# A change to a kernel

A Trainium2 kernel in Tile. Each change is traced through the code before it is run; then its result is given, and at the end why.

## The inputs

From the reference program:

~~~python
D_MODEL = 1024
BATCH = 1
SEQ = 128
DEPTH = 1
DEC_BATCH = 1
DEC_SEQ = 512
PAST_LEN = 128
GRID_W = 64
HEAD_DIM = 64
H_A = 8
H_B = 8
KV_B = 2
G_B = H_B // KV_B
W_A = H_A * HEAD_DIM
W_B = H_B * HEAD_DIM
KV_W_B = KV_B * HEAD_DIM
MIX_WIDTH = W_A + W_B
IN_WIDTH = 3 * W_A + W_B + 2 * KV_W_B
NA_ROWS = 8
NA_COLS = 16
SWA_WINDOW = 128
BLOCK = 128
D_FF = 2816
ROPE_THETA = 10000.0
EPS = 1e-6
NEG_INF = -1e30
kernel_name = 'hybrid_natten_swa_diffusion_step'
_first_inputs = setup_inputs
_narrow_inputs = setup_inputs
~~~

The reference program's inputs, by name, type and shape:

~~~text
x_prompt: float32 [1, 128, 1024]
x_sample: float32 [1, 512, 1024]
cache_a_k: float32 [1, 1, 128, 8, 64]
cache_a_v: float32 [1, 1, 128, 8, 64]
cache_b_k: float32 [1, 1, 128, 2, 64]
cache_b_v: float32 [1, 1, 128, 2, 64]
c: float32 [1, 1024]
c_ctx: float32 [1024]
w_mod: float32 [1, 1024, 6144]
b_mod: float32 [1, 6144]
g_mix_pre: float32 [1, 1024]
g_mix_post: float32 [1, 1024]
g_ffn_pre: float32 [1, 1024]
g_ffn_post: float32 [1, 1024]
w_in: float32 [1, 1024, 2304]
rpb_a: float32 [1, 8, 15, 31]
sink_b: float32 [1, 2, 4]
g_grp_a: float32 [1, 512]
g_grp_b: float32 [1, 512]
w_out: float32 [1, 1024, 1024]
w_up: float32 [1, 1024, 5632]
conv_w: float32 [1, 3, 5632]
conv_b: float32 [1, 5632]
w_down: float32 [1, 2816, 1024]
~~~

## The kernel

This version passes the check below. Parts that the changes do not touch are left out, as marked.

~~~python
from contextlib import ExitStack
import concourse.bass as bass
import concourse.tile as tile
from concourse import mybir
from concourse._compat import with_exitstack
from concourse.masks import make_identity
F32 = mybir.dt.float32
F32R = mybir.dt.float32r
ACTF = mybir.ActivationFunctionType
ALU = mybir.AluOpType
AX = mybir.AxisListType
D = 1024
KD = 8
T = 640
NP = 128
FF = 2816
NF = 22
EPS = 1e-6
NEG = -8e30
NU = 10
@with_exitstack
def trunk_kernel(
# ... lines 23 to 29 left out
):
    nc = tc.nc
    xp = x_prompt[0]
    xs = x_sample[0]
# ... lines 34 to 41 left out
    yp = y_prompt[0]
    ys = y_sample[0]
    wmod = w_mod[0]
    win = w_in[0]
    wout = w_out[0]
    wup = w_up[0]
    wdn = w_down[0]
    cp_ = ctx.enter_context(tc.tile_pool(name="const", bufs=1))
    up_ = ctx.enter_context(tc.tile_pool(name="u", bufs=NU))
    ws_ = ctx.enter_context(tc.tile_pool(name="ws", bufs=1))
    wr_ = ctx.enter_context(tc.tile_pool(name="wr", bufs=2))
    pp_ = ctx.enter_context(tc.tile_pool(name="p", bufs=6))
    fp_ = ctx.enter_context(tc.tile_pool(name="fp", bufs=2))
    qp_ = ctx.enter_context(tc.tile_pool(name="q", bufs=2))
    pt_ = ctx.enter_context(tc.tile_pool(name="pt", bufs=6))
    sm_ = ctx.enter_context(tc.tile_pool(name="sm", bufs=17))
    dr_ = ctx.enter_context(tc.tile_pool(name="dr", bufs=1, space=bass.MemoryType.DRAM))
    psg = ctx.enter_context(tc.tile_pool(name="psg", bufs=2, space=bass.MemoryType.PSUM))
    pss = ctx.enter_context(tc.tile_pool(name="pss", bufs=2, space=bass.MemoryType.PSUM))
    pst = ctx.enter_context(tc.tile_pool(name="pst", bufs=2, space=bass.MemoryType.PSUM))
    pso = ctx.enter_context(tc.tile_pool(name="pso", bufs=2, space=bass.MemoryType.PSUM))
    def const(shape, name, dt=F32):
        return cp_.tile(shape, dt, tag=name, name=name)
    def U(shape, name, dt=F32):
        return up_.tile(shape, dt, tag="u", name=name)
    wsn = [0]
    def WS(shape, name, i=None):
        if i is None:
            i = wsn[0] = 1 - wsn[0]
        return ws_.tile(shape, F32, tag=f"ws{i}", name=name)
    def PB(shape, name, dt=F32):
        return pp_.tile(shape, dt, tag="p", name=name)
    def FP(shape, name, dt=F32):
        return fp_.tile(shape, dt, tag="fp", name=name)
    def QT(shape, name, dt=F32):
        return qp_.tile(shape, dt, tag="q", name=name)
    def PT(shape, name, dt=F32):
        return pt_.tile(shape, dt, tag="pt", name=name)
    def SM(shape, name):
        return sm_.tile(shape, F32, tag="sm", name=name)
    PSB = {"g": psg, "s": pss, "t": pst, "o": pso}
    def PS(kind, name):
        return PSB[kind].tile([128, 512], F32, tag=kind, name=name)
    def f(ap):
        return ap.bitcast(F32)
    def act(out, in_, func=ACTF.Copy, **kw):
        return nc.scalar.activation(out=out, in_=in_, func=func, **kw)
    def tt(out, a, b, op, eng=None):
        return (eng or nc.vector).tensor_tensor(out=out, in0=a, in1=b, op=op)
    def ts(out, a, s1, s2, op0, op1=None, eng=None):
        e = eng or nc.vector
        if op1 is None:
            return e.tensor_scalar(out=out, in0=a, scalar1=s1, scalar2=None, op0=op0)
        return e.tensor_scalar(out=out, in0=a, scalar1=s1, scalar2=s2, op0=op0, op1=op1)
    def stt(out, a, s, b, op0, op1):
        return nc.vector.scalar_tensor_tensor(out=out, in0=a, scalar=s, in1=b, op0=op0, op1=op1)
    def split(hi, lo, src):
        act(hi, src)
        tt(lo, src, f(hi), ALU.subtract)
    def mm(out, l, r, start, stop, **kw):
        return nc.tensor.matmul(out, l, r, start=start, stop=stop, skip_group_check=True, **kw)
    def mm3(out, lh, ll, rh, rl, start, stop):
        mm(out, lh, rh, start, False)
        mm(out, lh, rl, False, False)
        mm(out, ll, rh, False, stop)
    ident = const([128, 128], "ident")
    sel = const([128, 2], "sel")
    T1 = const([128, 104], "T1")
    T2 = const([128, 176], "T2")
    cpad = const([128, KD, 32], "cpad")
    G1 = const([128, KD, 2], "G1")
    S1 = const([128, KD, 2], "S1")
    G2 = const([128, KD, 2], "G2")
    S2 = const([128, KD, 2], "S2")
    ones = const([128, 2], "ones")
    nhalf = const([128, 1], "nhalf")
    sink = const([128, 8], "sink")
    nsink = const([128, 8], "nsink")
    wmsk = const([128, 1152], "wmsk")
    rA = const([128, 5], "rA")
    rB = const([128, 5], "rB")
    ssA = const([128, 5], "ssA")
    ssB = const([128, 5], "ssB")
    W_MODT, W_C, W_CC, W_GM, W_GF, W_GA, W_GB, W_GMP, W_GFP = 0, 48, 56, 64, 72, 80, 84, 88, 96
    def rstd(ss, n, name):
        v = SM([128, 1], name + "v")
        ts(v, ss, 1.0 / n, EPS, ALU.mult, ALU.add, eng=nc.gpsimd)
        r = SM([128, 1], name + "r")
        tt(r, v, nhalf, ALU.pow, eng=nc.gpsimd)
        return r
    manual = ExitStack()
    manual.enter_context(tc.manual_schedule())
    make_identity(nc, ident)
    nc.vector.memset(ones, 1.0)
    nc.vector.memset(nhalf, -0.5)
    nc.vector.memset(ssA, 0.0)
    nc.vector.memset(ssB, 0.0)
    nc.vector.memset(cpad, 0.0)
    rp = FP([8, 15, 31], "rp")
    nc.scalar.dma_start(out=rp, in_=rpb_a[0])
    rows1 = FP([128, 128], "rows1")
    xp_ = [PT([128, 2, D], f"xs{t}") for t in range(3)]
    xt = [xp_[t // 2][:, t % 2, :] for t in range(5)]
    xsj = xs.rearrange("(r j c) d -> j r c d", r=8, j=8, c=8)
    for t in range(4):
        for jj in range(2):
            nc.sync.dma_start(out=xt[t][jj * 64:jj * 64 + 64, :], in_=xsj[2 * t + jj])
    nc.sync.dma_start(out=xt[4], in_=xp)
    for src, o, n in (
        (c_ctx.rearrange("(a b) -> a b", b=128), W_CC, 8),
        (c[0].rearrange("(a b) -> a b", b=128), W_C, 8),
        (b_mod[0].rearrange("(a b) -> a b", b=128), W_MODT, 48),
        (g_mix_pre[0].rearrange("(a b) -> a b", b=128), W_GM, 8),
        (g_ffn_pre[0].rearrange("(a b) -> a b", b=128), W_GF, 8),
        (g_grp_a[0].rearrange("(a b) -> a b", b=128), W_GA, 4),
        (g_mix_post[0].rearrange("(a b) -> a b", b=128), W_GMP, 8),
        (g_ffn_post[0].rearrange("(a b) -> a b", b=128), W_GFP, 8),
    ):
        nc.sync.dma_start(out=rows1[o:o + n, :], in_=src)
    for kv in range(2):
        nc.sync.dma_start(
# ... lines 163 to 168 left out
    PW = 48
# ... lines 170 to 173 left out
    def rev(ap, o, n):
        return bass.AP(tensor=ap.tensor, offset=ap.offset + 14 * 31 + o, ap=[list(ap.ap[0]), [-31, 15], [1, n]])
    ts(rpx[0][:, :, 15:31], rev(rp, 7, 16), 8.0, None, ALU.mult)
    ts(rpx[1][:, :, 8:39], rev(rp, 0, 31), 8.0, None, ALU.mult)
    scr = dr_.tile([2, 16, 120, PW], F32, name="scr")
    ftab = dr_.tile([2, 16, 120 * 32], F32, name="ftab")
    wm = {}
    vw = {}
    def load_wm(st):
        for i, o in enumerate((0, D)):
            t = U([128, KD, 256], f"wm{st}_{i}")
            nc.sync.dma_start(
                out=t, in_=wmod[:, o + st * 256:o + st * 256 + 256].rearrange("(k p) f -> p k f", p=128))
            wm[st, i] = t
    def load_vw(st):
        w = WS([128, 2, 512], "vw")
        nc.sync.dma_start(
            out=w, in_=win[st * 256:st * 256 + 256, 1024:1536].rearrange("(k p) f -> p k f", p=128))
        vw[st] = w
    def load_scr():
        for v in range(2):
            nc.sync.dma_start(
                out=scr[v].rearrange("q (h a) w -> h q (a w)", h=8),
                in_=rpx[v].rearrange("p a w -> p (a w)").unsqueeze(1).to_broadcast([8, 16, 720]),
            )
    def load_ftab():
        for v in range(2):
            sv = scr[v, 0]
            nc.sync.dma_start(
                out=ftab[v].rearrange("q (a k) -> q a k", k=32),
                in_=bass.AP(tensor=sv.tensor, offset=sv.offset + 15, ap=[[120 * PW - 1, 16], [PW, 120], [1, 32]]),
            )
    traw = {}
    def load_traw(h):
        traw[h] = t = PB([128, 2, 256], f"traw{h}")
        for v in range(2):
            for jj in range(2):
                fv = ftab[v]
                nc.sync.dma_start(
                    out=t[jj * 64:jj * 64 + 64, v, :],
                    in_=bass.AP(tensor=fv.tensor, offset=fv.offset + jj * 8 * 3840 + h * 480,
                                ap=[[32, 8], [3840, 8], [1, 256]]))
# ... lines 216 to 224 left out
    def x_norm(t):
        junk = wr_.tile([128, D], F32R, tag="wh", name="junk")
        ss = SM([128, 1], "ssx")
        act(junk, xt[t], ACTF.Square, accum_out=ss)
        r = rstd(ss, D, "rx")
        ts(xt[t], xt[t], r, None, ALU.mult)
    def x_trans(t):
        for kb in range(2):
            ps = PS("st"[kb], "pxs")
            for i in range(4):
                k = kb * 4 + i
                nc.tensor.transpose(ps[:, i * 128:i * 128 + 128], xt[t][:, k * 128:k * 128 + 128], ident)
            dst = xnT[kb][:, :, t * 128:t * 128 + 128]
            src = ps.rearrange("p (k t) -> p k t", k=4)
            if kb:
                nc.vector.tensor_copy(dst, src)
            else:
                act(dst, src)
    x_norm(0)
    x_norm(1)
    x_trans(0)
    x_norm(2)
    x_trans(1)
    ps = PS("o", "psr1")
    nc.tensor.transpose(ps[:, 0:104], rows1[0:104, :], ident[0:104, 0:104])
    nc.vector.tensor_copy(T1, ps[:, 0:104])
    x_norm(3)
    x_trans(2)
    x_norm(4)
    x_trans(3)
    for t_, o in ((0, W_CC), (1, W_C)):
        act(cpad[:, :, t_], T1[:, o:o + 8], ACTF.Silu)
    ts(nsink, sink, -1.0, None, ALU.mult, eng=nc.gpsimd)
    def ada_mm(ps_, chunks, c0, n):
        for k in range(KD):
            g = k % 4
            nc.tensor.matmul(
                ps_[32 * g:32 * g + 32, c0:c0 + n], cpad[:, k, :], chunks(k),
                start=(k < 4), stop=(k >= 4), tile_position=(0, 32 * g), skip_group_check=True,
            )
    def ada_sb(ps_):
        m = FP([128, 512], "m_sb")
        act(m, ps_)
        return m
    def ada_cols(m, lst, kind="g"):
        ps_ = PS(kind, "pscol")
        for i in range(4):
            nc.tensor.matmul(ps_[:, 2 * i:2 * i + 2], m[:, i * 128:i * 128 + 128], sel[:, 0:2], start=True, stop=True)
        for i0, n, Gt, St, k0, bcol, gcol in lst:
            pv = ps_[:, 2 * i0:2 * i0 + 2 * n].rearrange("p (k t) -> p k t", t=2)
# ... lines 275 to 285 left out
    hxH, hxL = hx[:, 0], hx[:, 1]
    def hh(k, lo, s):
        return (hL if lo else hH)[k // 4][:, k % 4, s]
    pv_ = [None] * 5
    vwt = {}
    VS = [slice(512, 640), None, slice(64, 192), slice(192, 320), slice(320, 448)]
    VO = (0, 2, 3, 4, 1)
    def ada1(st):
        ps = PS("o", "psada")
        for i in range(2):
            ada_mm(ps, lambda k, i=i: wm[st, i][:, k, :], 256 * i, 256)
        m = ada_sb(ps)
        ada_cols(m, [(0, 2, None, S1, 2 * st, 2 * st, 0), (2, 2, G1, None, 2 * st, 8 + 2 * st, W_GM)], "s")
    def vw_split(st):
        wh = wr_.tile([128, 2, 512], F32R, tag="wh", name="vwh")
        wl = wr_.tile([128, 2, 512], F32R, tag="wl", name="vwl")
        split(wh, wl, vw[st])
        vwt[st] = (wh, wl)
    def hidden(st):
        kb = st // 2
# ... lines 306 to 317 left out
    def va_mm(t, k):
        wh, wl = vwt[k // 2]
        l_ = (hxH[:, k, :], hxL[:, k, :]) if t == 1 else (hh(k, 0, VS[t]), hh(k, 1, VS[t]))
        mm3(pv_[t], l_[0], l_[1], wh[:, k % 2, :], wl[:, k % 2, :], k == 0, k == KD - 1)
    def va_k(k):
        if k == 0:
            for t, kd in zip(VO, "ggost"):
                pv_[t] = PS(kd, "psv")
        for t in VO:
            va_mm(t, k)
# ... lines 328 to 357 left out
        def perm(n, o, v, j0, nj, p0, p1):
            def run():
                b_ = traw[h][p0:p1, v, :]
                src = bass.AP(tensor=b_.tensor, offset=b_.offset + 7 * 32 + j0 * 8,
                              ap=[list(b_.ap[0]), [8, nj], [-32, 8], [1, 8]])
                dst = tb[p0:p1, o:o + nj * 64].rearrange("p (j r c) -> p j r c", r=8, c=8)
                e = perm_engs[n % len(perm_engs)]
                act(dst, src) if e is nc.scalar else e.tensor_copy(dst, src)
            return run
# ... lines 367 to 375 left out
    def wtile(src, f0):
        w = WS([128, KD, 128], "wst")
        nc.sync.dma_start(out=w, in_=src[:, f0:f0 + 128].rearrange("(k p) f -> p k f", p=128))
        wh = wr_.tile([128, KD, 128], F32R, tag="wh", name="wh")
        wl = wr_.tile([128, KD, 128], F32R, tag="wl", name="wl")
        split(wh, wl, w)
        return wh, wl
    class Stream:
        def __init__(self, srcs):
            self.srcs, self.w, self.s, self.nl, self.ns, self.nt = srcs, {}, {}, 0, 0, 0
        def load(self):
            if self.nl < len(self.srcs):
                w = self.w[self.nl] = WS([128, KD, 128], "wst", 0)
                for o, n, f0 in self.srcs[self.nl]:
                    nc.sync.dma_start(
                        out=w[:, :, o:o + n], in_=win[:, f0:f0 + n].rearrange("(k p) f -> p k f", p=128))
                self.nl += 1
        def split(self):
            if self.ns < len(self.srcs):
                wh = wr_.tile([128, KD, 128], F32R, tag="wh", name="wh")
                wl = wr_.tile([128, KD, 128], F32R, tag="wl", name="wl")
                split(wh, wl, self.w.pop(self.ns))
                self.s[self.ns] = (wh, wl)
                self.ns += 1
                self.load()
        def take(self):
            self.nt += 1
            return self.s.pop(self.nt - 1)
# ... lines 404 to 407 left out
    def splits(*parts):
        for h_, l_, s_ in parts:
            act(h_, s_)
        for h_, l_, s_ in parts:
            tt(l_, s_, f(h_), ALU.subtract)
    pend = []
    def flush():
        now, pend[:] = pend[:], []
        for fn in now:
            fn()
    def tgemm(w, ch):
        wh, wl = w
        ps_ = PS("g", "psg")
        s_ = slice(ch * 320, ch * 320 + 320)
        sd = side_gen(ps_[:, 320:450], m128)
# ... lines 423 to 432 left out
    RW = [slice(0, 64), slice(64, 128)]
    def scores(ps_, q, e, qs, kt, ks, W):
        r = RW[e]
        mm(ps_[:, 0:W], q[r, 0, qs], kt[r, 0, ks:ks + W], True, False)
        mm(ps_[:, 0:W], q[r, 0, qs], kt[r, 1, ks:ks + W], False, False)
        mm(ps_[:, 0:W], q[r, 1, qs], kt[r, 0, ks:ks + W], False, True)
    def k_ctx(kt, src, step, cnt):
        def dst(i):
            v = kt[:, i, :]
            return bass.AP(tensor=v.tensor, offset=v.offset, ap=[list(v.ap[0]), [step, cnt], [1, 128]])
        split(dst(0), dst(1), src.unsqueeze(1).to_broadcast([128, cnt, 128]))
    def prompt_k_out(kp, dst):
        pt = PS("t", "pst")
        nc.tensor.transpose(pt[:, 0:128], kp, ident)
        ko = FP([128, 128], "ko")
        nc.vector.tensor_copy(ko, pt[:, 0:128])
        nc.scalar.dma_start(out=dst, in_=ko)
    QK = {}
    def qk_gen(p):
# ... lines 452 to 463 left out
        QK[p] = (q, kt, vc)
        def part(o, src):
            n = src.shape[-1]
            return kt[:, 0, o:o + n], kt[:, 1, o:o + n], src
        w = stream.take()
        pt = PS("t", "pst")
# ... lines 470 to 475 left out
        def last():
            splits(part(704, ps3[:, 0:192]), part(1024, ps3[:, 192:320]))
            nc.vector.tensor_copy(cc[:, 2], ps3[:, 192:320])
            pend.append(lambda: prompt_k_out(cc[:, 2], nak[:, p * 128:p * 128 + 128]))
        pend.append(last)
    def soft1(ps_, W, tab, init):
        pb = PB([128, 512], "P")
        nm = SM([128, 1], "nm")
        nc.vector.tensor_tensor_reduce(
            out=pb[:, 0:W], in0=ps_[:, 0:W], in1=tab, scale=-0.125, scalar=init,
            op0=ALU.add, op1=ALU.min, accum_out=nm)
        sm = SM([128, 1], "smx")
        act(pb[:, 0:W], pb[:, 0:W], ACTF.Exp, scale=-1.0, bias=nm, accum_out=sm)
        return pb, nm, sm
    def soft2(pb, nm, sm, W, es, e):
        if es is not None:
            tt(sm, sm, es, ALU.add)
        rc = SM([128, 1], "rc")
        nc.vector.reciprocal(out=rc, in_=sm)
        ts(pb[:, 0:W], pb[:, 0:W], rc, None, ALU.mult, eng=nc.vector) if not e else act(pb[:, 0:W], pb[:, 0:W], scale=rc)
    def sink_exp(nm, hd):
        es = SM([128, 1], "es")
        act(es, sink[:, hd:hd + 1], ACTF.Exp, bias=nm)
        return es
    def pv_mm(ob, seq):
        c_, v, ph, pl = seq[0]
        mm(ob[:, c_], v, ph, True, False)
        for c2, v2, ph2, pl2 in seq[1:]:
            mm(ob[:, c2], v2, ph2, False, False)
            mm(ob[:, c2], v2, pl2, False, False)
        mm(ob[:, c_], v, pl, False, True)
    def o_sum(o, ob, e, N):
        s = RW[e]
        act(o[s, 0:N], ob[s])
        tt(o[s, 0:N], ob[RW[1 - e]], o[s, 0:N], ALU.add)
    def o_put(o, N, dH, dL, view, t0, ss):
        act(dH, view(o[:, 0:N]))
        tt(dL, view(o[:, 0:N]), f(dH), ALU.subtract)
        sqt = PB([128, 512], "sqt")
        act(jview(sqt) if view is jsrc else sqt[:, 0:N], view(o[:, 0:N]), ACTF.Square)
        nt = N // 128
        yield 0.22 * nt
        ps_ = PS("o", "psst")
        for t in range(nt):
            nc.tensor.matmul(ps_[:, 2 * t:2 * t + 2], sqt[:, t * 128:t * 128 + 128], ones, start=True, stop=True)
        yield 0.0
        tt(ss[:, t0:t0 + nt], ss[:, t0:t0 + nt], ps_[:, 0:2 * nt:2], ALU.add)
    KS = [(0, 320), (192, 384), (448, 384), (704, 320)]
    TS_ = [(576, 320), (320, 384), (192, 384), (0, 320)]
    TP = [(64, 192, 0), (0, 128, 256), (128, 256, 0), (0, 128, 192)]
    jview = lambda t: t.rearrange("p (r j c) -> p j r c", j=8, r=8)
    jsrc = lambda t: t.rearrange("p (j r c) -> p j r c", j=8, r=8)
    def natten_jobs(p):
# ... lines 529 to 557 left out
        def fin():
            vc = QK[p][2]
            o = PB([128, 512], "o32")
            for e in range(2):
                ob = PS("o", "psO")
                h = 2 * p + e
                V = lambda t: Vt[h // 4][:, t, h % 4, :, :].rearrange("p s d -> p (s d)")
                B = lambda a, b, n: tuple(x[:, a:b:n, :] for x in pts[e])
                pv_mm(ob, [
                    (slice(0, 512), vc[:, e, :, :].rearrange("p s d -> p (s d)"), *B(2, 12, 3)),
                    (slice(0, 256), V(2), *B(1, 4, 2)),
                    (slice(128, 384), V(3), *B(4, 7, 2)),
                    (slice(256, 512), V(4), *B(7, 10, 2)),
                    (slice(0, 128), V(1), *B(0, 1, 1)),
                    (slice(384, 512), V(1), *B(10, 11, 1)),
                ])
                yield 0.0 if e else 1.5
                o_sum(o, ob, e, 512)
            yield 0.0
            yield from o_put(o, 512, jview(oa[0][:, p, 128:640]), jview(oa[1][:, p, 128:640]), jsrc, 1, ssA)
        for i in range(4):
            for e in range(2):
                yield tile_job(i, e), (fin if (i, e) == (3, 1) else None)
    def prompt_job(qkt, ko, V, dst, ss, sk):
        t_ = []
        def job():
# ... lines 584 to 624 left out
        def fin():
            t = t_[0]
            ob = PS("o", "psO")
            for e in range(2):
                cs_ = slice(e * 128, e * 128 + 128)
                pv_mm(ob, [(cs_, V(e), t[:, 0, cs_], t[:, 1, cs_])])
            yield 0.0
            o = PB([128, 512], "o32")
            for e in range(2):
                o_sum(o, ob[:, e * 128:e * 128 + 128], e, 128)
            yield 0.0
            yield from o_put(o, 128, *dst(), lambda x: x, 0, ss)
        return job(), fin
    def stat(ss, dst):
        v = SM([128, 5], "stv")
        ts(v, ss, 1.0 / 512, EPS, ALU.mult, ALU.add, eng=nc.gpsimd)
        tt(dst, v, nhalf.to_broadcast([128, 5]), ALU.pow, eng=nc.gpsimd)
    m128 = T2[:, 0:128]
    sides = []
    def side_load(i=1):
        if sides and sides[0][1] is None:
            cb = sides[0][0]
            w = sides[0][1] = WS([128, KD, 128], "wms", i)
            nc.sync.dma_start(
                out=w, in_=wmod[:, cb * 128:cb * 128 + 128].rearrange("(k p) f -> p k f", p=128))
    def side_gen(ps_, m_, ahead=True):
        if not sides:
            return
        cb, w = sides.pop(0)
        what, k = cb // 8, cb % 8
        ada_mm(ps_, lambda k_: w[:, k_, :], 0, 128)
        yield 0.5
        act(m_, ps_[:, 0:128])
        if ahead:
            side_load()
        yield 0.0
        nc.tensor.matmul(ps_[:, 128:130], m_, sel[:, 0:2], start=True, stop=True, skip_group_check=True)
        yield 0.11
        bb = T1[:, cb:cb + 1].to_broadcast([128, 2])
        if what == 3:
            tt(S2[:, k, :], ps_[:, 128:130], bb, ALU.add)
        else:
            tmp = SM([128, 2], "gtmp")
            tt(tmp, ps_[:, 128:130], bb, ALU.add)
            if what == 4:
                ts(G2[:, k, :], tmp, 1.0, T1[:, W_GF + k:W_GF + k + 1], ALU.add, ALU.mult)
            else:
                gc = (W_GMP if what == 2 else W_GFP) + k
                ts((G1 if what == 2 else S1)[:, k, :], tmp, T1[:, gc:gc + 1], None, ALU.mult)
        yield 0.0
# ... lines 675 to 727 left out
    def vbt(t, kv):
        return (vb1 if t < 3 else vb2)[:, t % 3, kv, :]
    def put_vb(t, src):
        d = (vb1 if t < 3 else vb2)[:, t % 3, :, :].rearrange("p h (s d) -> p h s d", s=2)
        split(d[:, :, 0, :], d[:, :, 1, :], src.rearrange("p (h d) -> p h d", h=2))
    def rope(src, o, n, dH, dL):
        mask = [i ^ 16 for i in range(32)]
        rx = FP([128, 2, 320], "rx")
        x_, sh = rx[:, 0, 0:n], rx[:, 1, 0:n]
        tt(x_, src, cs[:, 0, o:o + n], ALU.mult)
        nc.vector.stream_shuffle(sh, src, mask)
        tt(sh, sh, cs[:, 1, o:o + n], ALU.mult)
        tt(x_, x_, sh, ALU.add)
        js = slice(o // 64, (o + n) // 64)
        split(jview(dH)[:, js], jview(dL)[:, js], x_.rearrange("p (j r c) -> p j r c", r=8, c=8))
# ... lines 743 to 760 left out
        pt = PS("t", "pstb")
        nc.tensor.transpose(pt[:, 0:128], ccb[:, 0], ident)
        def last():
            rope(p1[:, 0:192], 320, 192, dH, dL)
            split(kbt[:, 0, 768:896], kbt[:, 1, 768:896], p1[:, 192:320])
            nc.vector.tensor_copy(kbp, p1[:, 192:320])
            k_ctx(kbt, pt[:, 0:128], 640, 2)
            put_vb(5, ccb[:, 1])
            pend.append(lambda: prompt_k_out(kbp, nbk))
        pend.append(last)
    def vb_gen():
# ... lines 772 to 777 left out
        def a():
            act(vv[:, 5:8], p1[:, 0:192].rearrange("p (j r c) -> p j r c", j=3, r=8))
            act(vbT[:, 512:640], p1[:, 192:320])
            pend.append(b)
        def b():
            pt = PS("t", "pstb")
            for t in range(4):
                nc.tensor.transpose(pt[:, t * 128:t * 128 + 128], vbT[:, t * 128:t * 128 + 128], ident)
            pend.append(lambda: c_(pt))
        def c_(pt):
            for t in range(4):
                put_vb(1 + t, pt[:, t * 128:t * 128 + 128])
            pt2 = PS("t", "pstb")
            nc.tensor.transpose(pt2[:, 0:128], vbT[:, 512:640], ident)
            pend.append(lambda: d_(pt2))
        def d_(pt2):
            put_vb(0, pt2[:, 0:128])
            vbo = FP([128, 128], "vbo")
            nc.vector.tensor_copy(vbo, pt2[:, 0:128])
            nc.scalar.dma_start(out=nbv, in_=vbo)
        pend.append(a)
    QB = {}
    def qb_gen(g):
        q = QB[g] = QT([128, 2, T], f"qb{g}", F32R)
        w = stream.take()
        p0 = yield from tgemm(w, 0)
        dH, dL = q[:, 0, 0:512], q[:, 1, 0:512]
        pend.append(lambda: rope(p0[:, 0:320], 0, 320, dH, dL))
        p1 = yield from tgemm(w, 1)
        def last():
            rope(p1[:, 0:192], 320, 192, dH, dL)
            split(q[:, 0, 512:640], q[:, 1, 512:640], p1[:, 192:320])
        pend.append(last)
    KB = [(0, 384), (0, 512), (256, 512), (384, 384)]
    MO = [128, 512, 640, 0]
    TW = [(0, None, 1, 2), (0, 1, 2, 3), (3, 0, 1, 2), (2, 0, 1, None)]
    def window_jobs(g):
# ... lines 815 to 844 left out
        def fin():
            o = PB([128, 512], "o32")
            for kv in range(2):
                ob = PS("o", "psO")
                B = lambda a, b, n: tuple(x[:, a:b:n, :] for x in pts[kv])
                pv_mm(ob, [
                    (slice(0, 512), vbt(5, kv), *B(0, 16, 4)),
                    (slice(0, 256), vbt(1, kv), *B(2, 6, 3)),
                    (slice(0, 384), vbt(2, kv), *B(3, 10, 3)),
                    (slice(128, 512), vbt(3, kv), *B(7, 14, 3)),
                    (slice(256, 512), vbt(4, kv), *B(11, 15, 3)),
                ])
                yield 0.0 if kv else 1.7
                o_sum(o, ob, kv, 512)
            yield 0.0
            yield from o_put(o, 512, ob_[0][:, g, 128:640], ob_[1][:, g, 128:640], lambda x: x, 1, ssB)
# ... lines 861 to 863 left out
    def load_wo(grp, half, name):
        H = U([128, 4, 512], name + "H", F32R)
        L = U([128, 4, 512], name + "L", F32R)
# ... lines 867 to 883 left out
    Y = {}
    drained = []
    def wa_gen(half):
        H, L = load_wo(0, half, f"wa{half}")
# ... lines 888 to 905 left out
    def v_put(t):
        for i in range(2):
            src = pv_[t][:, i * 256:i * 256 + 256].rearrange("p (h d) -> p h d", d=64)
            split(Vt[i][:, t, :, 0, :], Vt[i][:, t, :, 1, :], src)
        if t == 0:
            vo = FP([128, 512], "vo")
            nc.vector.tensor_copy(vo, pv_[0])
            nc.scalar.dma_start(out=nav, in_=vo)
# ... lines 914 to 932 left out
    sides.extend([cb, None] for cb in list(range(24, 40)) + list(range(16, 24)))
    side_load()
    oa = [U([128, 4, T], f"oa{i}", F32R) for i in range(2)]
    ob_ = []
    def pre_natten(p):
        def run():
            fill_run(1e9)
            flush()
            if p < 3:
                fill.append((f"qk{p + 1}", qk_gen(p + 1)))
                for h in (2 * p + 2, 2 * p + 3):
                    bg.append(lambda h=h: load_traw(h))
                    bg.extend(tab_ops(h, (nc.gpsimd,)))
            else:
                fill.append(("kb", kb_gen()))
                fill.append(("vb", vb_gen()))
                fill.append(("qb0", qb_gen(0)))
        return run
    def pre_window(g):
        def run():
            fill_run(1e9)
            for _ in range(4 if g == 0 else 1):
                flush()
            if g == 0:
                ob_.extend(U([128, 4, T], f"ob{i}", F32R) for i in range(2))
            if g < 3:
                fill.append((f"qb{g + 1}", qb_gen(g + 1)))
            else:
                fill.append(("wa0", wa_gen(0)))
        return run
    slots = []
# ... lines 964 to 984 left out
    for sl in slots:
# ... lines 986 to 993 left out
    stat(ssB, rB)
    def load_gate(cols, name):
        gt = PT([128, 2, D], name)
        for t_ in range(2):
            for half in range(2):
                ps_ = PS("s", "psgt")
                for i in range(4):
                    nc.tensor.transpose(
                        ps_[:, i * 128:i * 128 + 128],
                        cols[:, half * 4 + i, t_:t_ + 1].to_broadcast([128, 128]), ident)
                o_ = gt[:, t_, half * 512:half * 512 + 512]
                if half:
                    act(o_, ps_)
                else:
                    nc.vector.tensor_copy(o_, ps_)
        return gt[:, 0], gt[:, 1]
    gg1 = load_gate(G1, "gga")
    wb = [load_wo(1, half, f"wb{half}") for half in range(2)]
    h2H = [U([128, 4, 644], f"h2H{i}", F32R) for i in range(2)]
    h2L = [U([128, 4, 644], f"h2L{i}", F32R) for i in range(2)]
    for h_ in h2H + h2L:
        for o, n in ((0, 1), (129, 2), (643, 1)):
            nc.vector.memset(f(h_[:, :, o:o + n]), 0.0)
    TO = [1, 131, 259, 387, 515]
    for t in range(5):
        sl = slice(t * 128, t * 128 + 128)
        ss2 = SM([128, 2], "ssy")
        for half in range(2):
            H, L = wb[half]
            ps_ = PS("g", "psyb")
            for k in range(4):
                mm3(ps_, ob_[0][:, k, sl], ob_[1][:, k, sl], H[:, k, :], L[:, k, :], k == 0, k == 3)
            yh = Y[t][:, half * 512:half * 512 + 512]
            stt(yh, ps_, rB[:, t:t + 1], yh, ALU.mult, ALU.add)
            jk = PB([128, 512], "jk")
            act(jk, yh, ACTF.Square, accum_out=ss2[:, half:half + 1])
        xr = WS([128, D], "xr")
        nc.scalar.dma_start(out=xr, in_=(xp if t == 0 else xs[(t - 1) * 128:t * 128, :]))
        ss = SM([128, 1], "ssyt")
        tt(ss, ss2[:, 0:1], ss2[:, 1:2], ALU.add, eng=nc.gpsimd)
        r = rstd(ss, D, "ry")
        stt(Y[t], Y[t], r, gg1[0 if t == 0 else 1], ALU.mult, ALU.mult)
        tt(Y[t], Y[t], xr, ALU.add)
        xn = PT([128, D], "xn")
        ssx = SM([128, 1], "ssx1")
        act(xn, Y[t], ACTF.Square, accum_out=ssx)
        r = rstd(ssx, D, "rx1")
        ts(xn, Y[t], r, None, ALU.mult)
        ty = 0 if t == 0 else 1
        for kb in range(2):
            pt = PS("t", "psh2")
            hf = PB([128, 512], "h2f")
            for kk in range(4):
                k = kb * 4 + kk
                nc.tensor.transpose(pt[:, kk * 128:kk * 128 + 128], xn[:, k * 128:k * 128 + 128], ident)
            for kk in range(4):
                k = kb * 4 + kk
                ks = slice(kk * 128, kk * 128 + 128)
                if kk % 2:
                    ts(hf[:, ks], pt[:, ks], G2[:, k, ty:ty + 1], S2[:, k, ty:ty + 1], ALU.mult, ALU.add)
                else:
                    act(hf[:, ks], pt[:, ks], ACTF.Identity, scale=G2[:, k, ty:ty + 1], bias=S2[:, k, ty:ty + 1])
            hv = hf.rearrange("p (k t) -> p k t", k=4)
            split(h2H[kb][:, :, TO[t]:TO[t] + 128], h2L[kb][:, :, TO[t]:TO[t] + 128], hv)
    for i in range(2):
        rows = PB([128, 128], "rows2")
        srcs = (conv_w[0, 0], conv_w[0, 1]) if i == 0 else (conv_w[0, 2], conv_b[0])
        for j in range(2):
            nc.scalar.dma_start(out=rows[j * 44:j * 44 + 44, :], in_=srcs[j].rearrange("(a b) -> a b", b=128))
        ps = PS("s", "psr2")
        nc.tensor.transpose(ps[:, 0:88], rows[0:88, :], ident[0:88, 0:88])
        nc.vector.tensor_copy(T2[:, i * 88:i * 88 + 88], ps[:, 0:88])
    CH = [(0, 322), (320, 324)]
    aT = []
    sides.extend([cb, None] for cb in range(40, 48))
    sd = iter(())
    for fi in range(NF):
        if fi == 6:
            gg2 = load_gate(S1, "ggb")
        if fi % 4 == 0:
            aT.append(U([128, 4, 642], f"aT{fi // 4}"))
        cv = []
        for gv in range(2):
            fo = gv * NF + fi
            wh, wl = wtile(wup, fo * 128)
            if gv == 0:
                cvp = PT([128, 2, 642], "cv")
            cvt = cvp[:, gv]
            w0, w1, w2, cb = (T2[:, i * 44 + fo:i * 44 + fo + 1] for i in range(4))
            for ch in range(2):
                c0, n = CH[ch]
                ps_ = PS("gsto"[(2 * fi + gv) % 4], "psu")
                if ch == 1 and sides:
                    side_load(None)
                    sd = side_gen(ps_[:, 324:454], PB([128, 128], "m2"), False)
                for k in range(KD):
                    if ch == 1 and k in (0, 3):
                        next(sd, None)
                    mm3(ps_[:, 0:n], wh[:, k, :], wl[:, k, :], h2H[k // 4][:, k % 4, c0:c0 + n],
                        h2L[k // 4][:, k % 4, c0:c0 + n], k == 0, k == KD - 1)
                if ch == 1:
                    next(sd, None)
                    next(sd, None)
                o_ = cvt[:, c0:c0 + n - 2]
                act(o_, ps_[:, 1:n - 1], ACTF.Identity, scale=w1, bias=cb)
                stt(o_, ps_[:, 0:n - 2], w0, o_, ALU.mult, ALU.add)
                stt(o_, ps_[:, 2:n], w2, o_, ALU.mult, ALU.add)
            cv.append(cvt)
        act(cv[0], cv[0], ACTF.Silu)
        tt(aT[fi // 4][:, fi % 4, :], cv[0], cv[1], ALU.mult)
    AO = [0, 130, 258, 386, 514]
    y0t = [PT([128, 4, 512], f"y0{i}") for i in range(2)]
    y0 = [y0t[t // 4][:, t % 4, :] for t in range(5)]
    kinds = [["g", "g", "s", "s", "t"], ["t", "o", "o", "g", "g"]]
    ssdc = const([128, 10], "ssdc")
    ssd = [[ssdc[:, half * 5 + t:half * 5 + t + 1] for t in range(5)] for half in range(2)]
    for half in range(2):
        fs = slice(half * 512, half * 512 + 512)
        pd = [PS(kinds[half][t], f"psd{half}{t}") for t in range(5)]
        ah = {}
        def down(t, wk, f0, j):
            aH, aL = ah[f0 // 4]
            i = f0 % 4
            sl = slice(AO[t], AO[t] + 128)
            mm3(pd[t], aH[:, i, sl], aL[:, i, sl], wk[0][:, j, :], wk[1][:, j, :], f0 == 0, f0 == NF - 1)
        def fin(t):
            if half == 0:
                nc.vector.tensor_copy(y0[t], pd[t])
                jk = PB([128, 512], "jk2")
                act(jk, pd[t], ACTF.Square, accum_out=ssd[0][t])
                return
            jk = PB([128, 512], "jk2")
            act(jk, pd[t], ACTF.Square, accum_out=ssd[1][t])
            ss = SM([128, 1], "ssdt")
            tt(ss, ssd[0][t], ssd[1][t], ALU.add, eng=nc.gpsimd)
            r = rstd(ss, D, "rd")
            g_ = gg2[0 if t == 0 else 1]
            stt(y0[t], y0[t], r, g_[:, 0:512], ALU.mult, ALU.mult)
            tt(Y[t][:, 0:512], y0[t], Y[t][:, 0:512], ALU.add)
            yb = PB([128, 512], "yb")
            stt(yb, pd[t], r, g_[:, 512:1024], ALU.mult, ALU.mult)
            tt(Y[t][:, 512:1024], yb, Y[t][:, 512:1024], ALU.add)
            nc.sync.dma_start(out=(yp if t == 0 else ys[(t - 1) * 128:t * 128, :]), in_=Y[t])
        wk = []
        for kk in range(11):
            w = WS([128, 2, 512], "wd")
            nc.sync.dma_start(
                out=w, in_=wdn[kk * 256:kk * 256 + 256, fs].rearrange("(k p) f -> p k f", p=128))
            wh = wr_.tile([128, 2, 512], F32R, tag="wh", name="wdh")
            wl = wr_.tile([128, 2, 512], F32R, tag="wl", name="wdl")
            split(wh, wl, w)
            wk.append((wh, wl))
            u, i2 = kk // 2, 2 * (kk % 2)
            if i2 == 0:
                ah[u] = (U([128, 4, 642], "aH", F32R), U([128, 4, 642], "aL", F32R))
            split(ah[u][0][:, i2:i2 + 2, :], ah[u][1][:, i2:i2 + 2, :], aT[u][:, i2:i2 + 2, :])
            if kk < 9:
                for j in range(2):
                    for t in range(5):
                        down(t, wk[kk], 2 * kk + j, j)
        for t in range(5):
            for kk in (9, 10):
                for j in range(2):
                    down(t, wk[kk], 2 * kk + j, j)
            fin(t)
def _consts():
# ... lines 1160 to 1177 left out
    L = np.where(k >= q, 0.0, NEG).astype(np.float32)
    H = np.where(k <= q, 0.0, NEG).astype(np.float32)
    Z = np.zeros((128, 128), np.float32)
# ... lines 1181 to 1187 left out
_INS = ['x_prompt', 'x_sample', 'cache_a_k', 'cache_a_v', 'cache_b_k', 'cache_b_v', 'c', 'c_ctx', 'w_mod', 'b_mod',
        'g_mix_pre', 'g_mix_post', 'g_ffn_pre', 'g_ffn_post', 'w_in', 'rpb_a', 'sink_b', 'g_grp_a', 'g_grp_b',
        'w_out', 'w_up', 'conv_w', 'conv_b', 'w_down']
_CONST = ['rope_cs', 'wmask_c', 'sel_c']
_OUTS = [((1, 128, 1024), 'float32'), ((1, 512, 1024), 'float32'), ((1, 1, 128, 8, 64), 'float32'),
         ((1, 1, 128, 8, 64), 'float32'), ((1, 1, 128, 2, 64), 'float32'), ((1, 1, 128, 2, 64), 'float32')]
def kernel(**inputs):
# ... lines 1195 to 1202 left out
    for name in _INS + _CONST:
        a = _np.ascontiguousarray(consts[name] if name in consts else inputs[name])
        arrays[f"in_{name}_dram"] = a
        args.append(nc.dram_tensor(f"in_{name}_dram", a.shape, _mybir.dt.from_np(a.dtype), kind="ExternalInput").ap())
    for i, (shape, dtype) in enumerate(_OUTS):
        dt = _mybir.dt.from_np(_np.dtype(dtype))
        args.append(nc.dram_tensor(f"out_{i}_dram", shape, dt, kind="ExternalOutput").ap())
# ... lines 1210 to 1214 left out
~~~

## The check

Each version is built for the chip and then run in the instruction-level simulator with its race detector on. The run must end, and the outputs must be finite and agree with the reference within bounds. A version can fail by a data race, a semaphore race, a deadlock, NaN or inf, wrong values, a read of memory that it has not written, or a refusal by the build. The simulator fills memory that was never written with NaN and refuses most reads of bytes that still belong to an earlier tile. Tile gives a tile its slot at its first write; tiles of one tag take their slots in the order in which the code first writes them, while other ready work may be reordered; a deadlock over slots is found when the kernel is built. The race detector takes semaphore waits and drains, with what follows from them, as order. Queue order serves between TensorE's matmuls and transposes, except in the row-tile case below; on another engine it does not order a compute instruction's write after an earlier compute instruction's read, whatever the distance. It also counts as data races, when nothing orders them, two engines on one PSUM bank and 32-partition quadrant, reads included; two matmuls from different row tiles of one tiling mode into one bank and quadrant; and two Pool instructions in which different Q7 cores both read or both write the same 16 partitions, the cores being counted from each operand's start partition. A wait on an engine's compute instruction covers its earlier compute instructions. Most reads of SBUF or PSUM bytes last written under another tensor's name are refused, padding included.

## Change 1, to the kernel above

~~~diff
--- before.py
+++ after.py
@@ -113,8 +113,8 @@
     S1 = const([128, KD, 2], "S1")
     G2 = const([128, KD, 2], "G2")
     S2 = const([128, KD, 2], "S2")
-    ones = const([128, 2], "ones")
-    nhalf = const([128, 1], "nhalf")
+    cst = const([128, 4], "cst")
+    ones, nhalf, zero = cst[:, 0:2], cst[:, 2:3], cst[:, 3:4]
     sink = const([128, 8], "sink")
     nsink = const([128, 8], "nsink")
     wmsk = const([128, 1152], "wmsk")
@@ -135,6 +135,7 @@
     nc.vector.memset(ones, 1.0)
     nc.vector.memset(nhalf, -0.5)
     nc.vector.memset(ssA, 0.0)
+    nc.vector.memset(zero, 0.0)
     nc.vector.memset(ssB, 0.0)
     nc.vector.memset(cpad, 0.0)
     rp = FP([8, 15, 31], "rp")
@@ -248,6 +249,8 @@
     ps = PS("o", "psr1")
     nc.tensor.transpose(ps[:, 0:104], rows1[0:104, :], ident[0:104, 0:104])
     nc.vector.tensor_copy(T1, ps[:, 0:104])
+    for o, n in ((W_GF, 8), (W_GMP, 16)):
+        ts(T1[:, o:o + n], T1[:, o:o + n], D ** 0.5, None, ALU.mult, eng=nc.gpsimd)
     x_norm(3)
     x_trans(2)
     x_norm(4)
@@ -1015,92 +1018,261 @@
         for o, n in ((0, 1), (129, 2), (643, 1)):
             nc.vector.memset(f(h_[:, :, o:o + n]), 0.0)
     TO = [1, 131, 259, 387, 515]
-    for t in range(5):
-        sl = slice(t * 128, t * 128 + 128)
-        ss2 = SM([128, 2], "ssy")
-        for half in range(2):
-            H, L = wb[half]
-            ps_ = PS("g", "psyb")
-            for k in range(4):
-                mm3(ps_, ob_[0][:, k, sl], ob_[1][:, k, sl], H[:, k, :], L[:, k, :], k == 0, k == 3)
-            yh = Y[t][:, half * 512:half * 512 + 512]
-            stt(yh, ps_, rB[:, t:t + 1], yh, ALU.mult, ALU.add)
-            jk = PB([128, 512], "jk")
-            act(jk, yh, ACTF.Square, accum_out=ss2[:, half:half + 1])
-        xr = WS([128, D], "xr")
-        nc.scalar.dma_start(out=xr, in_=(xp if t == 0 else xs[(t - 1) * 128:t * 128, :]))
-        ss = SM([128, 1], "ssyt")
-        tt(ss, ss2[:, 0:1], ss2[:, 1:2], ALU.add, eng=nc.gpsimd)
-        r = rstd(ss, D, "ry")
-        stt(Y[t], Y[t], r, gg1[0 if t == 0 else 1], ALU.mult, ALU.mult)
-        tt(Y[t], Y[t], xr, ALU.add)
-        xn = PT([128, D], "xn")
-        ssx = SM([128, 1], "ssx1")
-        act(xn, Y[t], ACTF.Square, accum_out=ssx)
-        r = rstd(ssx, D, "rx1")
-        ts(xn, Y[t], r, None, ALU.mult)
-        ty = 0 if t == 0 else 1
-        for kb in range(2):
-            pt = PS("t", "psh2")
-            hf = PB([128, 512], "h2f")
-            for kk in range(4):
-                k = kb * 4 + kk
-                nc.tensor.transpose(pt[:, kk * 128:kk * 128 + 128], xn[:, k * 128:k * 128 + 128], ident)
-            for kk in range(4):
-                k = kb * 4 + kk
-                ks = slice(kk * 128, kk * 128 + 128)
-                if kk % 2:
-                    ts(hf[:, ks], pt[:, ks], G2[:, k, ty:ty + 1], S2[:, k, ty:ty + 1], ALU.mult, ALU.add)
-                else:
-                    act(hf[:, ks], pt[:, ks], ACTF.Identity, scale=G2[:, k, ty:ty + 1], bias=S2[:, k, ty:ty + 1])
-            hv = hf.rearrange("p (k t) -> p k t", k=4)
-            split(h2H[kb][:, :, TO[t]:TO[t] + 128], h2L[kb][:, :, TO[t]:TO[t] + 128], hv)
     for i in range(2):
         rows = PB([128, 128], "rows2")
         srcs = (conv_w[0, 0], conv_w[0, 1]) if i == 0 else (conv_w[0, 2], conv_b[0])
         for j in range(2):
-            nc.scalar.dma_start(out=rows[j * 44:j * 44 + 44, :], in_=srcs[j].rearrange("(a b) -> a b", b=128))
+            nc.sync.dma_start(out=rows[j * 44:j * 44 + 44, :], in_=srcs[j].rearrange("(a b) -> a b", b=128))
         ps = PS("s", "psr2")
         nc.tensor.transpose(ps[:, 0:88], rows[0:88, :], ident[0:88, 0:88])
         nc.vector.tensor_copy(T2[:, i * 88:i * 88 + 88], ps[:, 0:88])
+    xrp = [PT([128, 2, D], "xr") for _ in range(2)] + [None]
+    xr = {}
+    def load_x(t):
+        if xrp[t // 2] is None:
+            xrp[t // 2] = PT([128, 2, D], "xr")
+        xr[t] = xrp[t // 2][:, t % 2, :]
+        nc.sync.dma_start(out=xr[t], in_=(xp if t == 0 else xs[(t - 1) * 128:t * 128, :]))
+    def rsq(a, b, name):
+        v = SM([128, 1], name + "v")
+        ts(v, a, b, D * EPS, ALU.add, ALU.add, eng=nc.gpsimd)
+        r = SM([128, 1], name + "r")
+        tt(r, v, nhalf, ALU.pow, eng=nc.gpsimd)
+        return r
+    ss2, xns = {}, {}
+    HV = [slice(0, 512), slice(512, 1024)]
+    pj = {}
+    def p_mm(t, half):
+        sl = slice(t * 128, t * 128 + 128)
+        H, L = wb[half]
+        ps_ = pj[t, half] = PS("gso"[(2 * t + half) % 3], "psyb")
+        for k in range(4):
+            mm3(ps_, ob_[0][:, k, sl], ob_[1][:, k, sl], H[:, k, :], L[:, k, :], k == 0, k == 3)
+    def p_y(t, half):
+        if half == 0:
+            ss2[t] = SM([128, 2], "ssy")
+        yh = Y[t][:, HV[half]]
+        stt(yh, pj.pop((t, half)), rB[:, t:t + 1], yh, ALU.mult, ALU.add)
+    def p_sq(t, half):
+        jk = PB([128, 512], "jk")
+        act(jk, Y[t][:, HV[half]], ACTF.Square, accum_out=ss2[t][:, half:half + 1])
+    def p_z(t, half):
+        yh = Y[t][:, HV[half]]
+        tt(yh, yh, gg1[0 if t == 0 else 1][:, HV[half]], ALU.mult, eng=(nc.vector if half else nc.gpsimd))
+    def p_r(t):
+        ry[t] = rsq(ss2[t][:, 0:1], ss2[t][:, 1:2], "ry")
+    def p_x(t):
+        stt(Y[t], Y[t], ry[t], xr[t], ALU.mult, ALU.add)
+    def p_sx(t):
+        xns[t] = QT([128, D], "xn")
+        act(xns[t], Y[t], ACTF.Square, accum_out=ss2[t][:, 0:1])
+        ry[t] = rsq(ss2[t][:, 0:1], zero, "rx1")
+    def p_n(t):
+        ts(xns[t], Y[t], ry[t], None, ALU.mult)
+    hfs = {}
+    ry = {}
+    def p_T(t):
+        for kb in range(2):
+            pt = PS("t", "psh2")
+            hfs[t, kb] = pt, PB([128, 512], "h2f")
+            for kk in range(4):
+                k = kb * 4 + kk
+                nc.tensor.transpose(pt[:, kk * 128:kk * 128 + 128], xns[t][:, k * 128:k * 128 + 128], ident)
+    def p_h(t, kb, kks, dve=False):
+        pt, hf = hfs[t, kb]
+        ty = 0 if t == 0 else 1
+        for kk in kks:
+            k = kb * 4 + kk
+            ks = slice(kk * 128, kk * 128 + 128)
+            if dve:
+                ts(hf[:, ks], pt[:, ks], G2[:, k, ty:ty + 1], S2[:, k, ty:ty + 1], ALU.mult, ALU.add)
+            else:
+                act(hf[:, ks], pt[:, ks], ACTF.Identity, scale=G2[:, k, ty:ty + 1], bias=S2[:, k, ty:ty + 1])
+    def p_s(t, kb, lo):
+        hv = hfs[t, kb][1].rearrange("p (k t) -> p k t", k=4)
+        h_, l_ = (x[kb][:, :, TO[t]:TO[t] + 128] for x in (h2H, h2L))
+        if lo:
+            tt(l_, hv, f(h_), ALU.subtract)
+        else:
+            act(h_, hv)
+    def p_hl1(t):
+        p_h(t, 1, (0, 1))
+        p_s(t, 1, 0)
+    wu = {}
+    wraw = {}
+    def up_w(fi, gv, early=False, part=0):
+        f0 = (gv * NF + fi) * 128
+        if early and part == 0:
+            w = WS([128, KD, 128], "wst")
+            nc.sync.dma_start(out=w, in_=wup[:, f0:f0 + 128].rearrange("(k p) f -> p k f", p=128))
+            u = U([128, 2, KD, 128], "wu", F32R)
+            wu[fi, gv] = u[:, 0], u[:, 1]
+            act(u[:, 0], w)
+            wraw[fi, gv] = w
+        elif early:
+            h_, l_ = wu[fi, gv]
+            tt(l_, wraw.pop((fi, gv)), f(h_), ALU.subtract)
+        else:
+            wu[fi, gv] = wtile(wup, f0)
     CH = [(0, 322), (320, 324)]
     aT = []
-    sides.extend([cb, None] for cb in range(40, 48))
+    cvs = {}
+    up = {}
     sd = iter(())
-    for fi in range(NF):
-        if fi == 6:
-            gg2 = load_gate(S1, "ggb")
+    def up_mm(fi, gv, ch):
+        nonlocal sd
+        wh, wl = wu[fi, gv]
+        if fi not in cvs:
+            cvs[fi] = PT([128, 2, 642], "cv")
+        c0, n = CH[ch]
+        ps_ = up[fi, gv, ch] = PS("gsot"[(2 * fi + gv) % 4], "psu")
+        side = ch == 1 and fi > 1
+        if side and sides:
+            side_load(None)
+            sd = side_gen(ps_[:, 324:454], PB([128, 128], "m2"), False)
+        for k in range(KD):
+            if side and k in (0, 3):
+                next(sd, None)
+            mm3(ps_[:, 0:n], wh[:, k, :], wl[:, k, :], h2H[k // 4][:, k % 4, c0:c0 + n],
+                h2L[k // 4][:, k % 4, c0:c0 + n], k == 0, k == KD - 1)
+        if side:
+            next(sd, None)
+            next(sd, None)
+    def up_ev(fi, gv, ch):
+        fo = gv * NF + fi
+        w0, w1, w2, cb = (T2[:, i * 44 + fo:i * 44 + fo + 1] for i in range(4))
+        c0, n = CH[ch]
+        ps_ = up.pop((fi, gv, ch))
+        o_ = cvs[fi][:, gv, c0:c0 + n - 2]
+        act(o_, ps_[:, 1:n - 1], ACTF.Identity, scale=w1, bias=cb)
+        stt(o_, ps_[:, 0:n - 2], w0, o_, ALU.mult, ALU.add)
+        stt(o_, ps_[:, 2:n], w2, o_, ALU.mult, ALU.add)
+    def up_ch(fi, gv, ch):
+        up_mm(fi, gv, ch)
+        up_ev(fi, gv, ch)
+    def up_act(fi):
         if fi % 4 == 0:
             aT.append(U([128, 4, 642], f"aT{fi // 4}"))
-        cv = []
+        cv = cvs[fi]
+        act(cv[:, 0], cv[:, 0], ACTF.Silu)
+        tt(aT[fi // 4][:, fi % 4, :], cv[:, 0], cv[:, 1], ALU.mult)
+    for t in range(4):
+        load_x(t)
+    for gv in range(2):
+        up_w(0, gv)
+    manual = ExitStack()
+    manual.enter_context(tc.manual_schedule())
+    sides.extend([cb, None] for cb in range(40, 48))
+    act_sides = []
+    def side_next():
+        for x in sides:
+            if x[1] is None:
+                x[1] = WS([128, KD, 128], "wms")
+                nc.sync.dma_start(
+                    out=x[1], in_=wmod[:, x[0] * 128:x[0] * 128 + 128].rearrange("(k p) f -> p k f", p=128))
+                return
+    tn = [0]
+    def tick():
+        tn[0] += 1
+        for g_ in list(act_sides):
+            if next(g_, None) is None:
+                act_sides.remove(g_)
+        if sides and len(act_sides) < 2 and tn[0] > 7:
+            g_ = side_gen(PS("gso"[len(sides) % 3], "psada"), PB([128, 128], "m2"), False)
+            act_sides.append(g_)
+            next(g_)
+            side_next()
+    side_next()
+    side_next()
+    p_mm(0, 0)
+    p_y(0, 0)
+    p_sq(0, 0)
+    p_z(0, 0)
+    for t in range(5):
+        p_mm(t, 1)
+        tick()
+        if t > 2:
+            tick()
+        p_y(t, 1)
+        if t == 4:
+            p_s(2, 1, 1)
+        p_sq(t, 1)
+        p_z(t, 1)
+        p_r(t)
+        if t > 0:
+            p_n(t - 1)
+        if True and 1 < t < 4:
+            p_hl1(t - 2)
+        p_x(t)
+        tick()
+        if t > 2:
+            tick()
+        if True and 1 < t < 4:
+            p_s(t - 2, 1, 1)
+        if t < 4:
+            p_mm(t + 1, 0)
+            p_y(t + 1, 0)
+            if t > 0:
+                p_T(t - 1)
+        else:
+            up_mm(0, 0, 0)
+            p_T(3)
+        tick()
+        if t > 2:
+            tick()
+        if t > 0:
+            p_h(t - 1, 0, range(4))
+            p_h(t - 1, 1, (2, 3), True)
+            p_s(t - 1, 0, 0)
+            p_s(t - 1, 0, 1)
+            if t >= 3 or not True:
+                p_hl1(t - 1)
+                if t != 3:
+                    p_s(t - 1, 1, 1)
+        if t < 4:
+            p_sq(t + 1, 0)
+        p_sx(t)
+        tick()
+        if t > 2:
+            tick()
+        if t < 4:
+            p_z(t + 1, 0)
+        if t == 2:
+            load_x(4)
+    up_mm(0, 1, 0)
+    while act_sides:
+        tick()
+    up_w(1, 0, True, 0)
+    p_n(4)
+    up_w(1, 0, True, 1)
+    p_T(4)
+    up_mm(1, 0, 0)
+    up_ev(0, 0, 0)
+    p_h(4, 0, range(4))
+    p_h(4, 1, (2, 3), True)
+    p_s(4, 0, 0)
+    p_s(4, 0, 1)
+    p_hl1(4)
+    p_s(4, 1, 1)
+    up_w(1, 1, True, 0)
+    up_w(1, 1, True, 1)
+    up_ev(0, 1, 0)
+    up_mm(1, 1, 0)
+    up_ev(1, 0, 0)
+    up_ev(1, 1, 0)
+    manual.close()
+    for fi in range(2):
         for gv in range(2):
-            fo = gv * NF + fi
-            wh, wl = wtile(wup, fo * 128)
-            if gv == 0:
-                cvp = PT([128, 2, 642], "cv")
-            cvt = cvp[:, gv]
-            w0, w1, w2, cb = (T2[:, i * 44 + fo:i * 44 + fo + 1] for i in range(4))
+            up_ch(fi, gv, 1)
+        up_act(fi)
+    for fi in range(2, NF):
+        if fi == 8:
+            gg2 = load_gate(S1, "ggb")
+        for gv in range(2):
+            up_w(fi, gv)
             for ch in range(2):
-                c0, n = CH[ch]
-                ps_ = PS("gsto"[(2 * fi + gv) % 4], "psu")
-                if ch == 1 and sides:
-                    side_load(None)
-                    sd = side_gen(ps_[:, 324:454], PB([128, 128], "m2"), False)
-                for k in range(KD):
-                    if ch == 1 and k in (0, 3):
-                        next(sd, None)
-                    mm3(ps_[:, 0:n], wh[:, k, :], wl[:, k, :], h2H[k // 4][:, k % 4, c0:c0 + n],
-                        h2L[k // 4][:, k % 4, c0:c0 + n], k == 0, k == KD - 1)
-                if ch == 1:
-                    next(sd, None)
-                    next(sd, None)
-                o_ = cvt[:, c0:c0 + n - 2]
-                act(o_, ps_[:, 1:n - 1], ACTF.Identity, scale=w1, bias=cb)
-                stt(o_, ps_[:, 0:n - 2], w0, o_, ALU.mult, ALU.add)
-                stt(o_, ps_[:, 2:n], w2, o_, ALU.mult, ALU.add)
-            cv.append(cvt)
-        act(cv[0], cv[0], ACTF.Silu)
-        tt(aT[fi // 4][:, fi % 4, :], cv[0], cv[1], ALU.mult)
+                up_ch(fi, gv, ch)
+        up_act(fi)
     AO = [0, 130, 258, 386, 514]
     y0t = [PT([128, 4, 512], f"y0{i}") for i in range(2)]
     y0 = [y0t[t // 4][:, t % 4, :] for t in range(5)]
@@ -1117,23 +1289,19 @@
             sl = slice(AO[t], AO[t] + 128)
             mm3(pd[t], aH[:, i, sl], aL[:, i, sl], wk[0][:, j, :], wk[1][:, j, :], f0 == 0, f0 == NF - 1)
         def fin(t):
+            g_ = gg2[0 if t == 0 else 1][:, fs]
+            jk = PB([128, 512], "jk2")
+            act(jk, pd[t], ACTF.Square, accum_out=ssd[half][t])
             if half == 0:
-                nc.vector.tensor_copy(y0[t], pd[t])
-                jk = PB([128, 512], "jk2")
-                act(jk, pd[t], ACTF.Square, accum_out=ssd[0][t])
+                tt(y0[t], pd[t], g_, ALU.mult)
                 return
-            jk = PB([128, 512], "jk2")
-            act(jk, pd[t], ACTF.Square, accum_out=ssd[1][t])
-            ss = SM([128, 1], "ssdt")
-            tt(ss, ssd[0][t], ssd[1][t], ALU.add, eng=nc.gpsimd)
-            r = rstd(ss, D, "rd")
-            g_ = gg2[0 if t == 0 else 1]
-            stt(y0[t], y0[t], r, g_[:, 0:512], ALU.mult, ALU.mult)
-            tt(Y[t][:, 0:512], y0[t], Y[t][:, 0:512], ALU.add)
+            r = rsq(ssd[0][t], ssd[1][t], "rd")
             yb = PB([128, 512], "yb")
-            stt(yb, pd[t], r, g_[:, 512:1024], ALU.mult, ALU.mult)
-            tt(Y[t][:, 512:1024], yb, Y[t][:, 512:1024], ALU.add)
-            nc.sync.dma_start(out=(yp if t == 0 else ys[(t - 1) * 128:t * 128, :]), in_=Y[t])
+            tt(yb, pd[t], g_, ALU.mult)
+            dst = yp if t == 0 else ys[(t - 1) * 128:t * 128, :]
+            for h_, y_ in enumerate((y0[t], yb)):
+                stt(Y[t][:, HV[h_]], y_, r, Y[t][:, HV[h_]], ALU.mult, ALU.add)
+                nc.sync.dma_start(out=dst[:, HV[h_]], in_=Y[t][:, HV[h_]])
         wk = []
         for kk in range(11):
             w = WS([128, 2, 512], "wd")
~~~

### Trace

1. Hunks in order.
 - `ones`, `nhalf` become slices of const tile `cst`, and `zero` is new; one memset is added.
 - `T1` columns 72..79 and 88..103 are multiplied by `D ** 0.5` on Pool.
 - The projection loop becomes `p_*` helpers. PSUM tags g, s, o, t; xr moves to tag pt, xn to tag q; the first two FFN tiles (`up_w`, `up_mm`, `up_ev`) are pulled in, with weights for fi=1 in tag u. The middle runs under a second `tc.manual_schedule()`, with `tick` driving the side modulations.
 - The FFN loop is regrouped, and `gg2` moves to fi 8.
 - `fin` multiplies by the gate first, uses `rsq`, and stores each half separately.

2. `cst`. Every column is written: 0:2 by 1.0, 2 by -0.5, 3 by 0.0, all in the opening section before any reader. `nhalf.to_broadcast([128, 5])` now acts on a slice, the same form as `T1[:, cb:cb + 1].to_broadcast([128, 2])`. Nothing is unwritten here.

3. Does the scaling agree? `rsq` gives (a+b+D·EPS)^-0.5, which is rstd/sqrt(D). It is used for ry, rx1 and rd. G1 is built as `tmp * T1[:, gc]` with gc in 88..95, G2 with `T1[:, W_GF + k]` in 72..79, S1 with 96..103. All three carry sqrt(D) once, and the scaling immediately follows the copy into `T1`, ahead of all side work. `W_GM` (64..71) and W_GA/W_GB (80..87) stay untouched, and `rstd` in `x_norm` is unchanged. The values match.

4. Is `ts(v, a, b, D * EPS, ...)` legal on Pool with b a [128,1] operand? All operands are fp32 in SBUF and start at partition 0, so cores line up. The Trainium skill does not say anything against a pointer scalar on this engine. `p_z` on Pool touches `Y` and `gg1`, SBUF only. No PSUM operand reaches Pool.

5. Data order in one trip. For (t,half): `p_y` writes Y, `p_sq` takes the square sum, and only then `p_z` multiplies by the gate. For t+1 half 0, `p_y` comes after `p_mm`, `p_sq` later, `p_z` last. `p_r(t)` then follows both squares. `p_x(t)` uses `ry[t]` and `xr[t]`; `p_sx(t)` comes afterwards, overwriting `ss2[t][:, 0:1]` and rebinding `ry[t]`. `p_n(t-1)` in trip t therefore reads the rx1 value. Accumulation overwrites, as the unzeroed `ss` in `x_norm` shows. Each tile gets `p_n` before `p_T`, tile 4 included.

6. Is h2 complete before `up_mm(0, 0, 0)` in trip 4? It reads columns 0..321: tiles 0 (1..128), 1 (131..258), 2 (259..386) and the zero columns.
 - Tile 0: kb0 in trip 1; kb1 in trip 2 by `p_hl1(0)` and `p_s(0,1,1)`.
 - Tile 1: the same in trips 2 and 3.
 - Tile 2: kb0 and `p_hl1(2)` in trip 3; its low part by `if t == 4: p_s(2, 1, 1)`, before the matmul.
 - Tiles 3 and 4 are finished before the ch 1 matmuls.
 Every column has a writer first.

7. Tag t, two slots. `p_T(t-1)` takes both. kb0 is freed by `p_h(...,0,range(4))` in the same trip; kb1 by `p_hl1`, in trip t+1 ahead of the next `p_T` for tiles 0 and 1, in the same trip for tiles 2 and 3. `up_mm(1, 1, 0)` takes t after `p_hl1(4)`. No cycle.

8. Tags g, s, o under `tick`, two slots each. Ticks 1..7 start nothing. Tick 8 (end of trip 1): side 0, len 8, in o. Trip 2: `p_mm(2,1)` takes the second o; tick 9 starts side 1 in s; `p_mm(3,0)` uses g; side 0 ends at tick 12, where side 2 starts in g. Trip 3: `p_mm(3,1)` in s, where side 1 has had its last read at tick 12; tick 13 side 3 in o, tick 16 side 4 in s, `p_mm(4,0)` in the second o, tick 17 side 5 in g, tick 20 side 6 in o. Trip 4: `p_mm(4,1)` in g, tick 21 side 7 in s, which ends at tick 25. `up_mm(0,0,0)` takes g, the others s and o. At most two live tiles per tag. Yields of 0.0 are not None, so `tick` retires a generator only at its end.

9. Tags ws0/ws1, one slot each. The two `side_next` calls alternate; each later one follows `next(g_)`, whose `ada_mm` has issued the last reads of the tile two back, which is the tile in that slot. `up_w(1, 0, True, 0)` follows side 6's slot and `up_w(1, 1, ...)` side 7's; both sides have been consumed. No instruction waits on one later in the code.

10. Tag u, ten slots. Live before: ob_ 2, wb 4, h2 4. `wu` for fi=1 is written after `p_mm(4, 1)`, the last read of ob_ and wb. Its 8192 bytes fit the 10304-byte slot. Later: h2 4 and aT up to 6; `wu` dies with fi=1. The wh/wl pair holds fi=0 in both slots, and nothing takes a third until fi=2.

11. Tags pt, q, p. Where `Y` lives is left out (`wa_gen`). Even with three pt tiles for it, gga and two xr make six, and `load_x(4)` comes after `p_x(1)`, which ends the first xr. cv is first written after gga and the other xr tiles are done; then 3+gg2+2 cv, and 3+gg2+2 y0 at the end. xn(t) needs xn(t-2), released by `p_T(t-2)` in trip t-1. In p, two m2, two or three h2f and a passing jk stay within six. In sm, a tile's few statistics beside gtmp stay below 17.

12. Manual scope: where the first one closes is left out. The second opens and closes within printed lines; `nonlocal sd` has a binding, and `ry` is bound before its first call.

13. `fin`. ACT and VectorE both read `pd[t]`; Tile serializes engines on one bank. y0 holds half 0 times its gate, `yb` half 1; each is scaled by r and added to Y before its own store. `ssd` for both halves is written before `rsq`.

14. Weighing. No fault followed from the printed lines. The riskiest new access is the early `up_mm(0, 0, 0)` reading tile 2's low part, closed by `if t == 4: p_s(2, 1, 1)`. What remains is the Pool pointer scalar and the unseen home of Y. The forecast is a pass.

Verdict before the run: it passes the check (chance of passing: 82 in 100).

### Result

The version passed the check.

## Why change 1 passed

A near version deadlocked:

~~~text
DeadlockException: Deadlock detected!
Tile wst_5017 (needed by I-5018, InstDMACopy from kernel.py::1107) is waiting for a slot of tag 'ws0' of pool 'ws' (bufs=1); all of that tag's slots are held by wms_4856.
Tile psu_5136 (needed by I-5137, InstMatmult from kernel.py::102) is waiting for a slot of tag 'o' of pool 'pso' (bufs=2); all of that tag's slots are held by psada_4954, psu_4977.
Tile wst_5448 (needed by I-5449, InstDMACopy from kernel.py::381) is waiting for a slot of tag 'ws1' of pool 'ws' (bufs=1); all of that tag's slots are held by wst_5321.
If the tiles on a line above must be live at the same time, raise bufs= for their tag or give some of them another tag.
[cut]
~~~

From that version to this one:

~~~diff
--- before.py
+++ after.py
@@ -1178,5 +1178,5 @@
             if next(g_, None) is None:
                 act_sides.remove(g_)
-        if sides and len(act_sides) < 2 and tn[0] > 8:
+        if sides and len(act_sides) < 2 and tn[0] > 7:
             g_ = side_gen(PS("gso"[len(sides) % 3], "psada"), PB([128, 128], "m2"), False)
             act_sides.append(g_)
@@ -1192,4 +1192,6 @@
         p_mm(t, 1)
         tick()
+        if t > 2:
+            tick()
         p_y(t, 1)
         if t == 4:
@@ -1204,4 +1206,6 @@
         p_x(t)
         tick()
+        if t > 2:
+            tick()
         if True and 1 < t < 4:
             p_s(t - 2, 1, 1)
@@ -1215,4 +1219,6 @@
             p_T(3)
         tick()
+        if t > 2:
+            tick()
         if t > 0:
             p_h(t - 1, 0, range(4))
@@ -1228,4 +1234,6 @@
         p_sx(t)
         tick()
+        if t > 2:
+            tick()
         if t < 4:
             p_z(t + 1, 0)
@@ -1233,8 +1241,9 @@
             load_x(4)
     up_mm(0, 1, 0)
+    while act_sides:
+        tick()
     up_w(1, 0, True, 0)
     p_n(4)
     up_w(1, 0, True, 1)
-    tick()
     p_T(4)
     up_mm(1, 0, 0)
@@ -1252,6 +1261,4 @@
     up_ev(1, 0, 0)
     up_ev(1, 1, 0)
-    while act_sides:
-        tick()
     manual.close()
     for fi in range(2):
~~~

The easiest break was in pool `ws`: two one-slot tags, `ws0` and `ws1` (`bufs=1`) shared by the side weights `wms` and the early `up_w` loads. A slot frees only after the `ada_mm` reading its `wms` has been issued.

Here the eight sides start at ticks 8, 9, 12, 13, 16, 17, 20 and 21, out of 28 in the loop. Sides 6 and 7 have therefore been read before `up_w(1, 0, True, 0)`. `while act_sides:` now stands before that call too; by this count it finds nothing left.

The near version had `tn[0] > 8` and 20 loop ticks, so starts fell at 9, 10, 13, 14, 17 and 18. Side 6 began at tick 21, the lone `tick()` after `up_w(1, 0, True, 1)`. Side 7 waited for the final `while`, behind `up_mm(1, 1, 0)` on TensorE. That matmul needs weights from `up_w(1, 1, True, 0)`, whose load needs side 7's slot: a cycle.

The message fits: `wst_5017` (likely that load) waits for ws0, held by `wms_4856` (likely side 7). The `o` line follows: `psada_4954` (likely side 6) and `psu_4977` (likely `up_mm(1, 0, 0)`) were never evacuated. The slot rule comes from the message, the order from the code. The deadlock was found at build, so nothing was run.

On a chip. No chip run of this version is shown, and a pass in the simulator leaves that open.

The trace in hindsight. The forecast was right. Step 9 decided it, on the tick count of step 8: "No instruction waits on one later in the code" is just what the near version violated. Recounting gives the same starts, 8, 9, 12, 13, 16, 17, 20 and 21, the same tags and the end at tick 25.

Step 14 ranked the early read of tile 2's low part as riskiest; the near run shows the side-weight slots broke more readily.

The pass settles the Pool pointer scalar for the build and the simulator only, and shows the pt tag fits. Step 11 rested on the left-out home of `Y`, and step 12 on the unseen close of the first manual scope.

To carry over. When loads sharing single-buffer slots are hoisted among generator-driven side work in a manual schedule, count the ticks to show each slot's last reader is issued before any TensorE instruction that depends on the slot's next load.
